# A change to a kernel

A Trainium2 kernel in Tile. Each change is traced through the code before it is run; then its result is given, and at the end why.

## The inputs

From the reference program:

~~~python
D_MODEL = 1024
BATCH = 1
SEQ = 1024
DEPTH = 1
N_HEADS = 8
HEAD_DIM = 64
V_DIM = 2 * HEAD_DIM
ATTN_QK = N_HEADS * 2 * HEAD_DIM
ATTN_V = N_HEADS * V_DIM
Q_BLOCK = 128
POOL_WINDOWS = (2, 4, 8, 16)
N_POOL_GROUPS = len(POOL_WINDOWS)
POOL_GROUP_IN = 128
POOL_IN = N_POOL_GROUPS * POOL_GROUP_IN
POOL_GROUP_OUT = D_MODEL // N_POOL_GROUPS
N_BRANCHES = 2
IN_COLS = 2 * ATTN_QK + ATTN_V + POOL_IN + N_BRANCHES * D_MODEL
D_FF = -(-8 * D_MODEL // (3 * 256)) * 256
ALPHA = (2 * DEPTH) ** 0.25
BETA = (8 * DEPTH) ** -0.25
LN_EPS = 1e-5
RMS_EPS = 1e-5
N_MOD = 6
kernel_name = "hybrid_diffattn_multipool_deepnorm_block"
_first_inputs = setup_inputs
_drawn_inputs = setup_inputs
def setup_inputs(seed: int = 0) -> dict:
    key = jax.random.key(seed)
    ks = jax.random.split(key, 20)
    n = jax.random.normal
    f32 = jnp.float32
    L, D = DEPTH, D_MODEL
    return {
        "x": n(ks[0], (BATCH, SEQ, D), f32),
        "c": n(ks[1], (BATCH, D), f32),
        "w_ada": n(ks[2], (L, D, N_MOD * D), f32) * (0.5 * D ** -0.5),
        "b_ada": n(ks[3], (L, N_MOD * D), f32) * 0.01,
        "w_in": n(ks[4], (L, D, IN_COLS), f32) * D ** -0.5,
        "lambda_q1": n(ks[5], (L, HEAD_DIM), f32) * 0.1,
        "lambda_k1": n(ks[6], (L, HEAD_DIM), f32) * 0.1,
        "lambda_q2": n(ks[7], (L, HEAD_DIM), f32) * 0.1,
        "lambda_k2": n(ks[8], (L, HEAD_DIM), f32) * 0.1,
        "sub_g": 1.0 + 0.02 * n(ks[9], (L, V_DIM), f32),
        "w_pool": n(ks[10], (L, N_POOL_GROUPS, POOL_GROUP_IN, POOL_GROUP_OUT), f32) * POOL_GROUP_IN ** -0.5,
        "pool_scale": 1.0 + 0.1 * n(ks[11], (L, D), f32),
        "w_out": n(ks[12], (L, D, D), f32) * (BETA * D ** -0.5),
        "ln1_g": 1.0 + 0.02 * n(ks[13], (L, D), f32),
        "ln1_b": 0.02 * n(ks[14], (L, D), f32),
        "w_ffn_in": n(ks[15], (L, D, 2 * D_FF), f32) * D ** -0.5,
        "w_ffn_out": n(ks[16], (L, D_FF, D), f32) * (BETA * D_FF ** -0.5),
        "ln2_g": 1.0 + 0.02 * n(ks[17], (L, D), f32),
        "ln2_b": 0.02 * n(ks[18], (L, D), f32),
    }
def setup_inputs(seed=0):
    import zlib
    import numpy as np
    out = dict(_first_inputs(seed))
    spreads = {}
    factors = {'b_ada': 8.0,
     'lambda_q1': 200.0,
     'lambda_k1': 8.0,
     'lambda_q2': 8.0,
     'lambda_k2': 8.0,
     'sub_g': 46.866,
     'pool_scale': 24.286,
     'ln1_g': 21.752,
     'ln1_b': 21.79,
     'ln2_g': 24.916,
     'ln2_b': 24.381,
     'w_ffn_in': 4.001,
     'w_ffn_out': 3.888}
    for name, (base, spread) in spreads.items():
        noise = np.random.default_rng([zlib.crc32(name.encode()), seed]).standard_normal(out[name].shape)
        drawn = base * np.exp(spread * noise) if base else spread * noise
        out[name] = __import__('jax').numpy.asarray(drawn.astype(out[name].dtype))
    for name, factor in factors.items():
        out[name] = (out[name] * factor).astype(out[name].dtype)
    return out
def setup_inputs(seed=0):
    import zlib
    import numpy as np
    out = dict(_drawn_inputs(seed))
    spreads = {}
    factors = {'sub_g': 2.883, 'ln1_b': 2.696, 'ln2_g': 2.98, 'ln2_b': 2.963}
    for name, (base, spread) in spreads.items():
        noise = np.random.default_rng([zlib.crc32(name.encode()), seed]).standard_normal(out[name].shape)
        drawn = base * np.exp(spread * noise) if base else spread * noise
        out[name] = __import__('jax').numpy.asarray(drawn.astype(out[name].dtype))
    for name, factor in factors.items():
        out[name] = (out[name] * factor).astype(out[name].dtype)
    return out
~~~

## The kernel

This version passes the check below. Parts that the changes do not touch are left out, as marked.

~~~python
import math
from contextlib import ExitStack
import concourse.bass as bass
import concourse.tile as tile
from concourse import mybir
from concourse.masks import make_identity
from concourse._compat import with_exitstack
F32 = mybir.dt.float32
F32R = mybir.dt.float32r
F16 = mybir.dt.float16
I32 = mybir.dt.int32
AF = mybir.ActivationFunctionType
ALU = mybir.AluOpType
PSUM = bass.MemoryType.PSUM
DRAM = bass.MemoryType.DRAM
P = 128
S = 1024
D = 1024
KT = D // P
NH = 8
DH = 64
DFF = 2816
NF = DFF // P
HF = 512
ALPHA = 2.0 ** 0.25
EPS = 1e-5
LAMBDA_INIT = 0.8 - 0.6 * math.exp(0.0)
OSH = 2.0 ** -44
LAM_MAX = 1e26
# ... lines 30 to 36 left out
):
# ... lines 38 to 45 left out
    const = ctx.enter_context(tc.tile_pool(name="const", bufs=1))
    small = ctx.enter_context(tc.tile_pool(name="small", bufs=3))
    big = ctx.enter_context(tc.tile_pool(name="big", bufs=1, reuse_waits="tile"))
    wp = ctx.enter_context(tc.tile_pool(name="wp", bufs=2, reuse_waits="tile"))
    pp = ctx.enter_context(tc.tile_pool(name="pp", bufs=1, space=PSUM))
    dram = ctx.enter_context(tc.tile_pool(name="dram", bufs=1, space=DRAM))
    def ps_s(nm):
        return pp.tile([P, 1024], F32, tag="s", bufs=2, name=nm)
    def ps_g(nm):
        return pp.tile([P, HF], F32, tag="x", bufs=4, name=nm)
    def ps_tr(nm):
        return pp.tile([P, 4, P], F32, tag="x", bufs=4, name=nm)
    ps_av = ps_g
    mixD = dram.tile([2, D, S], F32, tag="mixD", name="mixD")
    poolD = dram.tile([D, S], F32, tag="poolD", name="poolD")
    x1D = dram.tile([S, D], F32, tag="x1D", name="x1D")
    woD = dram.tile([D, D], F32, tag="woD", name="woD")
    midD = dram.tile([2, NF, P, HF], F32, tag="midD", name="midD")
    ident = const.tile([P, P], F32, name="ident")
    make_identity(nc, ident)
    ones = const.tile([P, P], F32, name="ones")
    nc.vector.memset(ones, 1.0)
    table = const.tile([P, 1920], F16, name="table")
    cols = const.tile([P, 57], F32, name="cols")
    cact = const.tile([P, KT], F32, name="cact")
    modc = const.tile([P, 48], F32, name="modc")
    psc = const.tile([P, KT], F32, name="psc")
    subc = const.tile([P, 1], F32, name="subc")
    nlam = const.tile([P, 1], F32, name="nlam")
    mhalf = const.tile([P, 4], F32, name="mhalf")
    nc.gpsimd.memset(mhalf, -0.5)
    def rsqrt(y, v, n, nm):
        nc.gpsimd.tensor_tensor(y, v, mhalf[:, 0:n], op=ALU.pow)
    def split(hi, lo, src, eng=None):
        nc.scalar.copy(hi, src)
        (eng or nc.vector).tensor_tensor(lo, src, hi.bitcast(F32), op=ALU.subtract)
    def mm3(ps, lh, ll, rh, rl, start, stop, skip=False):
        nc.tensor.matmul(ps, lh, rh, start=start, stop=False, skip_group_check=skip)
        nc.tensor.matmul(ps, lh, rl, start=False, stop=False, skip_group_check=skip)
        nc.tensor.matmul(ps, ll, rh, start=False, stop=stop, skip_group_check=skip)
    def load_raw(src, nm):
        raw = wp.tile([P, KT, P], F32, tag="raw", bufs=3, name=nm)
        nc.sync.dma_start(raw, src)
        return raw
    def wprep(src, nm, pool=None, pre="w", bufs=2, eng=None):
        raw = load_raw(src, nm + "_r")
        pool = pool or wp
        hi = pool.tile([P, KT, P], F32R, tag=pre + "hi", bufs=bufs, name=nm + "_h")
        lo = pool.tile([P, KT, P], F32R, tag=pre + "lo", bufs=bufs, name=nm + "_l")
        split(hi, lo, raw, eng)
        return hi, lo
    def wcols(w, c0):
        return w[:, c0:c0 + P].rearrange("(k p) c -> p k c", p=P)
    hT_h = big.tile([P, KT, S], F32R, tag="A", name="hT_h")
    hT_l = big.tile([P, KT, S], F32R, tag="B", name="hT_l")
    def proj(w, hf, nm):
        ps = ps_g(nm)
        hi, lo = w
        for k in range(KT):
            mm3(ps, hi[:, k, :], lo[:, k, :],
                hT_h[:, k, hf * HF:(hf + 1) * HF], hT_l[:, k, hf * HF:(hf + 1) * HF],
                k == 0, k == KT - 1)
        return ps
    def ln_stats(src, mv, nm):
        st = small.tile([P, 2, 6], F32, tag="bst", name=nm)
        for i in range(2):
            nc.vector.bn_stats(st[:, i, :], src[:, i * HF:(i + 1) * HF])
        nc.vector.bn_aggr(mv, st)
    def rstd_of(mv, n, nm):
        v = small.tile([P, n], F32, tag="rv%d" % n, name=nm + "_v")
        y = small.tile([P, n], F32, tag="ry%d" % n, bufs=4, name=nm + "_y")
        nc.gpsimd.tensor_scalar(v, mv, EPS, None, op0=ALU.add)
        rsqrt(y, v, n, nm)
        return y
    def norm(dst, src, nm):
        m = small.tile([P, 2], F32, tag="nmv", name=nm + "mv")
        ln_stats(src, m, nm + "st")
        r = rstd_of(m[:, 1:2], 1, nm + "rs")
        nc.vector.tensor_scalar(dst, src, m[:, 0:1], r, op0=ALU.subtract, op1=ALU.mult)
    def norm_affine(z, g, b, nm):
        m = small.tile([P, 2], F32, tag="nmv", name=nm + "mv")
        ln_stats(z, m, nm + "st")
        r = rstd_of(m[:, 1:2], 1, nm + "rs")
        nc.vector.scalar_tensor_tensor(z, z, m[:, 0:1], g, op0=ALU.subtract, op1=ALU.mult)
        nc.vector.scalar_tensor_tensor(z, z, r, b, op0=ALU.mult, op1=ALU.add)
    def finish(t, z, g, b):
        norm_affine(z, g, b, "n1_%d" % t)
        nc.sync.dma_start(x1D[t * P:(t + 1) * P, :], z)
    acc_tiles = {}
    def ada_step(j, k, pool):
        raw = wp.tile([P, D], F32, tag="raw", bufs=3, name="ada_%d_%d" % (j, k))
        nc.sync.dma_start(raw, wada[k * P:(k + 1) * P, j * D:(j + 1) * D])
        if k == 0:
            acc_tiles[j] = pool.tile([P, D], F32, tag="acc", bufs=1, name="acc%d" % j)
            nc.vector.tensor_scalar(acc_tiles[j], raw, cact[:, 0:1], None, op0=ALU.mult)
        else:
            nc.vector.scalar_tensor_tensor(acc_tiles[j], raw, cact[:, k:k + 1], acc_tiles[j],
                                           op0=ALU.mult, op1=ALU.add)
    def ada_fin(j):
        ps = ps_av("adaps%d" % j)
        for k in range(KT):
            nc.tensor.matmul(ps[:, k:k + 1], acc_tiles[j][:, k * P:(k + 1) * P], ones[:, 0:1],
                             start=True, stop=True)
        nc.vector.tensor_tensor(modc[:, j * KT:(j + 1) * KT], ps[:, 0:KT],
                                cols[:, j * KT:(j + 1) * KT], op=ALU.add)
        if j == 4:
            nc.vector.tensor_scalar(modc[:, j * KT:(j + 1) * KT], modc[:, j * KT:(j + 1) * KT],
                                    1.0, None, op0=ALU.add)
    def bcast_cols(ps, colv, n):
        for i in range(n):
            nc.tensor.matmul(ps[:, i * P:(i + 1) * P], colv[:, i:i + 1].to_broadcast((P, P)), ident,
                             start=True, stop=True, is_transpose=True)
    def bcast_row2(dst, j, banks):
        for i in range(2):
            bcast_cols(banks[i], modc[:, j * KT + 4 * i:j * KT + 4 * i + 4], 4)
            nc.scalar.copy(dst[:, i * HF:(i + 1) * HF], banks[i])
    def bcast_row(dst, j):
        for i in range(2):
            ps = ps_g("bps%d_%d" % (j, i))
            bcast_cols(ps, modc[:, j * KT + 4 * i:j * KT + 4 * i + 4], 4)
            nc.scalar.copy(dst[:, i * HF:(i + 1) * HF], ps)
    batch = [("u", 3, 3072 + 3 * P), ("u", 2, 3072 + 2 * P), ("q", 0, 0)]
    wb = {}
    with tc.tile_pool(name="pre", bufs=1, reuse_waits="tile") as pre:
        stage = pre.tile([P, P], F32, name="stage")
        stc = pre.tile([KT, P], F32, name="stc")
# ... lines 172 to 176 left out
        def ada_load(g):
            for nm, c0 in (("sc", D), ("sh", 0)):
                raw = pre.tile([P, KT, 256], F32, tag="x", bufs=6, name="r%s%d" % (nm, g))
                nc.sync.dma_start(raw, wada[:, c0 + g * 256:c0 + (g + 1) * 256].rearrange("(k p) c -> p k c", p=P))
                ada[nm, g] = raw
        xt = []
        for i in range(4):
            t = pre.tile([P, 2, D], F32, tag="x", bufs=6, name="x%d" % i)
# ... lines 185 to 190 left out
        ctanh = pre.tile([P, KT], F32, name="ctanh")
# ... lines 192 to 194 left out
        nT = pre.tile([P, KT, S], F32, name="nT")
        mv = [pre.tile([P, 2, 2], F32, tag="mv", bufs=4, name="mv%d" % b) for b in range(4)]
        rs = {}
        def x_stats(b):
            for i in range(2):
                ln_stats(xt[2 * b + i], mv[b][:, i, :], "xs%d" % (2 * b + i))
            rs[b] = rstd_of(mv[b][:, :, 1], 2, "rsx%d" % b)
        def x_norm(b):
            for i in range(2):
                ti = 2 * b + i
                nc.vector.tensor_scalar(xt[ti], xt[ti], mv[b][:, i, 0:1], rs[b][:, i:i + 1],
                                        op0=ALU.subtract, op1=ALU.mult)
                ps = ps_s("xtr%d" % ti).rearrange("p (a b) -> p a b", b=P)
                for k in range(KT):
                    nc.tensor.matmul(ps[:, k, :], xt[ti][:, k * P:(k + 1) * P], ident,
                                     start=True, stop=True, is_transpose=True)
                nc.scalar.copy(nT[:, :, ti * P:(ti + 1) * P], ps)
        accs, rows, psms = {}, {}, {}
        def ada_gemv(g, nms=("sc", "sh")):
            for nm in nms:
                accs[nm, g] = pre.tile([P, 256], F32, tag="a" + nm, bufs=2, name="a%s%d" % (nm, g))
            for kk in range(KT):
                for nm in nms:
                    raw, a = ada[nm, g], accs[nm, g]
                    if kk == 0:
                        nc.vector.tensor_scalar(a, raw[:, 0, :], cact[:, 0:1], None, op0=ALU.mult)
                    else:
                        nc.vector.scalar_tensor_tensor(a, raw[:, kk, :], cact[:, kk:kk + 1], a,
                                                       op0=ALU.mult, op1=ALU.add)
        def ada_gemv_pe(g, nm):
            ps = ps_g("gps%d" % g)
            for k in range(KT):
                nc.tensor.matmul(ps[0:1, 0:256], cact[:, k:k + 1], ada[nm, g][:, k, :],
                                 start=k == 0, stop=k == KT - 1)
            rows[nm, g] = pre.tile([1, 256], F32, tag="row", bufs=2, name="row%d" % g)
            nc.scalar.copy(rows[nm, g], ps[0:1, 0:256])
        def ada_cols(g, nms=("sc", "sh")):
            if g not in psms:
                psms[g] = ps_g("psm%d" % g)
            for nm in nms:
                for q in range(2):
                    o = psms[g][:, 2 * (nm == "sh") + q:2 * (nm == "sh") + q + 1]
                    qs = slice(q * P, (q + 1) * P)
                    if (nm, g) in rows:
                        nc.tensor.matmul(o, rows[nm, g][:, qs], ident[0:1, 0:1],
                                         start=True, stop=True, is_transpose=True)
                    else:
                        nc.tensor.matmul(o, accs[nm, g][:, qs], ones[:, 0:1], start=True, stop=True)
        def ada_h(g):
            psm = psms[g]
            ks = slice(2 * g, 2 * g + 2)
            kt_ = slice(KT + 2 * g, KT + 2 * g + 2)
            nc.vector.scalar_tensor_tensor(modc[:, kt_], psm[:, 0:2], 1.0, cols[:, kt_], op0=ALU.add, op1=ALU.add)
            nc.vector.tensor_tensor(modc[:, ks], psm[:, 2:4], cols[:, ks], op=ALU.add)
        def h_tile(k, eng=None):
            hfp = pre.tile([P, S], F32, tag="hf", bufs=2, name="hf%d" % k)
            nc.scalar.activation(hfp, nT[:, k, :], AF.Identity, bias=modc[:, k:k + 1],
                                 scale=modc[:, KT + k:KT + k + 1])
            split(hT_h[:, k, :], hT_l[:, k, :], hfp, eng)
        pb = {("u", 3): ps_s("pbu3"), ("u", 2): ps_s("pbu2")}
        pq = []
        def batch_mm(g0, n0=0, n1=6, step=1):
            if not pq:
                pq.extend((ps_g("pbq0"), ps_g("pbq1")))
            for k, (nm, g, _) in [(k, b) for k in (2 * g0, 2 * g0 + 1) for b in batch][n0:n1:step]:
                for hf in range(2):
                    cs = slice(hf * HF, (hf + 1) * HF)
                    ps = pq[hf] if nm == "q" else pb[nm, g][:, cs]
                    mm3(ps, wb[nm, g][0][:, k, :], wb[nm, g][1][:, k, :],
                        hT_h[:, k, cs], hT_l[:, k, cs], k == 0, k == KT - 1)
        def new_w(tag, nm, pool=wp, bufs=2):
            return pool.tile([P, KT, P], F32R, tag=tag, bufs=bufs, name=nm)
        def batch_w(n, raw):
            nm, gg, _ = batch[n]
            wb[nm, gg] = tuple(new_w(tg, "wb%d%s" % (n, tg), *((wp, 2) if n < 2 else (pre, 1))) for tg in ("whi", "wlo"))
            nc.scalar.copy(wb[nm, gg][0], raw)
        def batch_lo(n, raw):
            hi, lo = wb[batch[n][0:2]]
            nc.gpsimd.tensor_tensor(lo, raw, hi.bitcast(F32), op=ALU.subtract)
        def distances(i):
            it = pre.tile([P, 960], I32, tag="hf", bufs=2, name="it%d" % i)
            tf = pre.tile([P, 960], F32, tag="hf", bufs=2, name="tf%d" % i)
            nc.gpsimd.iota(it, pattern=[[-1, 960]], base=896 - 960 * i, channel_multiplier=1)
            nc.gpsimd.tensor_copy(tf, it)
            return tf
        def distances_end(i, tf):
            nc.vector.scalar_tensor_tensor(table[:, i * 960:(i + 1) * 960], tf, -1.0, tf,
                                           op0=ALU.mult, op1=ALU.min)
# ... lines 283 to 346 left out
        lamv = pre.tile([P, 4, DH], F32, name="lamv")
# ... lines 348 to 352 left out
        lp = pre.tile([P, 2, DH], F32, name="lp")
        l4 = lamv.rearrange("p (a b) d -> p a b d", b=2)
        nc.vector.tensor_tensor(lp, l4[:, :, 0, :], l4[:, :, 1, :], op=ALU.mult)
        le = pre.tile([P, 2], F32, name="le")
# ... lines 357 to 361 left out
    vec, pol = nc.vector.tensor_tensor, nc.gpsimd.tensor_tensor
    zs, s1_, s2_, n2_, pt_, hf_ = {}, {}, {}, {}, {}, {}
    def stats_of(src, nm):
        st = small.tile([P, 2, 6], F32, tag="bst", name=nm + "st")
        for i in range(2):
            nc.vector.bn_stats(st[:, i, :], src[:, i * HF:(i + 1) * HF])
        return stats_end(st, nm)
    def stats_end(st, nm):
        m = small.tile([P, 2], F32, tag="smv", bufs=8, name=nm + "mv")
        r = small.tile([P, 1], F32, tag="srs", bufs=8, name=nm + "rs")
        nc.vector.bn_aggr(m, st)
        nc.gpsimd.tensor_scalar(r, m[:, 1:2], EPS, None, op0=ALU.add)
        rsqrt(r, r, 1, nm)
        return m, r
    def affine(z, st, g, b):
        m, r = st
        nc.vector.scalar_tensor_tensor(z, z, m[:, 0:1], g, op0=ALU.subtract, op1=ALU.mult)
        nc.vector.scalar_tensor_tensor(z, z, r, b, op0=ALU.mult, op1=ALU.add)
    tcol = lambda t: slice((t % 4) * P, (t % 4 + 1) * P)
    def turn(t, n2):
        pt = []
        if t == 7:
            p8 = ps_s("m2_7t")
            pt = [p8[:, k * P:(k + 1) * P] for k in range(KT)]
        else:
            for q in range(2):
                p4 = ps_tr("m2_%dt%d" % (t, q))
                pt += [p4[:, i, :] for i in range(4)]
        for k in range(KT):
            nc.tensor.matmul(pt[k], n2[:, k * P:(k + 1) * P], ident, start=True, stop=True, is_transpose=True)
        return pt
    def modulate(dst, pt):
        for k in range(KT):
            nc.scalar.activation(dst[:, k, :], pt[k], AF.Identity,
                                 bias=modc[:, 24 + k:25 + k], scale=modc[:, 32 + k:33 + k])
    def S2(t):
        s2_[t] = stats_of(zs[t], "m2_%d" % t)
    def N(t):
        n2_[t] = zs[t] if t < 4 else cp.tile([P, D], F32, tag="n2", bufs=2, name="m2_%dn" % t)
        m, r = s2_[t]
        nc.vector.tensor_scalar(n2_[t], zs[t], m[:, 0:1], r, op0=ALU.subtract, op1=ALU.mult)
    def T(t):
        pt_[t] = turn(t, n2_[t])
    def M(t):
        hf_[t] = hr[:, :, tcol(t)] if t > 3 else zs[t].rearrange("p (a b) -> p a b", b=P)
        modulate(hf_[t], pt_[t])
    with ExitStack() as ctx2:
        at1 = ctx2.enter_context(tc.tile_pool(name="at1", bufs=1, reuse_waits="tile"))
        kd, qd, vt, gate = {}, {}, {}, {}
        def evac_q(h, hf, ps):
            sc = 2.0 ** (h - 2)
            for m in range(2):
                r = slice(m * DH, (m + 1) * DH)
                o = slice((1 - m) * DH, (2 - m) * DH)
                t = at1.tile([P, 2, HF], F32R, tag="qd%d" % m, bufs=3, name="q%d_%d_%d" % (h, hf, m))
                nc.scalar.mul(t[r, 0, :], ps[r, :], sc)
                nc.vector.scalar_tensor_tensor(t[r, 1, :], ps[r, :], sc, t[r, 0, :].bitcast(F32),
                                               op0=ALU.mult, op1=ALU.subtract)
                nc.sync.dma_start(t[o].bitcast(F32), t[r].bitcast(F32))
                qd[h, hf, m] = t
        def evac_k(h, hf, ps):
            cs = slice(hf * HF, (hf + 1) * HF)
            for m in range(2):
                if hf == 0:
                    kd[h, m] = at1.tile([P, S], F32R, tag="kd%d" % m, bufs=2, name="k%d_%d" % (h, m))
                t = kd[h, m]
                r = slice(m * DH, (m + 1) * DH)
                o = slice((1 - m) * DH, (2 - m) * DH)
                nc.scalar.copy(t[r, cs], ps[r, :])
                nc.vector.tensor_tensor(t[o, cs], ps[r, :], t[r, cs].bitcast(F32), op=ALU.subtract)
        def evac_v(h, hf, ps):
            if hf == 0:
                vt[h] = (at1.tile([P, KT, P], F32R, tag="vh", name="vh%d" % h),
                         at1.tile([P, KT, P], F32R, tag="vl", name="vl%d" % h))
            vT = at1.tile([P, HF], F32, tag="vT", name="vT%d_%d" % (h, hf))
            nc.scalar.copy(vT, ps)
            pt = ps_g("vtr%d_%d" % (h, hf))
            for i in range(4):
                nc.tensor.matmul(pt[:, i * P:(i + 1) * P], vT[:, i * P:(i + 1) * P], ident,
                                 start=True, stop=True, is_transpose=True)
            ks = slice(4 * hf, 4 * hf + 4)
            split(vt[h][0][:, ks, :], vt[h][1][:, ks, :], pt.rearrange("p (a b) -> p a b", b=P))
        pool_on_right = tc.tile_pool(name="pl", bufs=1, side="right", reuse_waits="tile")
        with pool_on_right as pl:
            u, pc = {}, {}
            def u_evac(g, srcs):
                u[g] = pl.tile([P, S + 16], F32, tag="u", bufs=3, name="u%d" % g)
                nc.vector.memset(u[g][:, 0:8], 0.0)
                nc.vector.memset(u[g][:, S + 8:S + 16], 0.0)
                for hf in range(2):
                    nc.scalar.copy(u[g][:, 8 + hf * HF:8 + (hf + 1) * HF], srcs[hf])
            def window(g):
                hw = 1 << g
                ug = u[g]
                cur = pl.tile([P, S + 16], F32, tag="wa", name="wa%d" % g)
# ... lines 457 to 459 left out
                for lev in range(g):
                    nxt = pl.tile([P, S + 16], F32, tag="wb" if lev % 2 == 0 else "wa", name="w%d_%d" % (g, lev))
# ... lines 462 to 467 left out
                ed = small.tile([P, 16], F32, tag="ed", bufs=2, name="ed%d" % g)
# ... lines 469 to 476 left out
                ph = pl.tile([P, S], F32R, tag="ph", name="ph%d" % g)
                pll = pl.tile([P, S], F32R, tag="pl", name="pl%d" % g)
# ... lines 479 to 481 left out
            def wpool(g):
                wr = pl.tile([P, 256], F32, tag="wr", name="wr%d" % g)
                nc.sync.dma_start(wr, w_pool[0, g])
                wh = pl.tile([P, 256], F32R, tag="wh", name="wph%d" % g)
                wl = pl.tile([P, 256], F32R, tag="wl", name="wpl%d" % g)
                split(wh, wl, wr)
                wpl[g] = (wh, wl)
            def pool_mm(g):
                wh, wl = wpl[g]
                ph, pll = pc[g]
                for m in range(2):
                    mi = 2 * g + m
                    for hf in range(2):
# ... lines 495 to 498 left out
                        po_ = pl.tile([P, HF], F32, tag="po", bufs=3, name="po%d_%d" % (mi, hf))
# ... lines 500 to 526 left out
        at = ctx2.enter_context(tc.tile_pool(name="at2", bufs=1, reuse_waits="tile"))
        def evac_gate(which, h, hf, ps):
            if hf == 0:
                gate[which, h] = at.tile([P, S], F32, tag="gate%s" % which, name="g%s%d" % (which, h))
            nc.scalar.activation(gate[which, h][:, hf * HF:(hf + 1) * HF], ps, AF.Tanh, scale=0.5)
        def scores(h, j, zt):
# ... lines 533 to 535 left out
            for m in range(2):
# ... lines 537 to 544 left out
                t = at.tile([P, S], F32, tag="s%d" % m, bufs=2, name="e%d_%d_%d" % (h, j, m))
                nm = small.tile([P, 1], F32, tag="nm", bufs=6, name="nm%d_%d_%d" % (h, j, m))
# ... lines 547 to 551 left out
            c1 = small.tile([P, 1], F32, tag="c1", bufs=4, name="c1_%d_%d" % (h, j))
# ... lines 553 to 556 left out
        def transposes(h, j, a, aT):
            js = slice((j % 2) * P, (j % 2 + 1) * P)
            for q in range(2):
                pt = ps_tr("at%d_%d_%d" % (h, j, q))
                for i in range(4):
                    kt = 4 * q + i
                    nc.tensor.matmul(pt[:, i, :], a[:, kt * P:(kt + 1) * P], ident,
                                     start=True, stop=True, is_transpose=True)
                split(aT[0][:, 4 * q:4 * q + 4, js], aT[1][:, 4 * q:4 * q + 4, js], pt)
        def av(h, g, aT, o_sb, sq):
            ps = ps_av("av%d_%d" % (h, g))
            vh, vl = vt[h]
            for k in range(KT):
                mm3(ps[:, 0:256], vh[:, k, :], vl[:, k, :], aT[0][:, k, :], aT[1][:, k, :],
                    k == 0, k == KT - 1)
            gs = slice((g % 2) * 256, (g % 2 + 1) * 256)
            nc.scalar.copy(o_sb[:, gs], ps[:, 0:256])
            nc.scalar.activation(sq[:, gs], ps[:, 0:256], AF.Square, scale=OSH)
        def rms(h, hf, sq, zt):
# ... lines 576 to 580 left out
            ms = small.tile([P, 4], F32, tag="ms", name=nm + "s")
            nc.scalar.copy(ms, ps[:, 0:4])
            zz = small.tile([P, 4], F32, tag="zz", name=nm + "z")
            v = small.tile([P, 4], F32, tag="zv", name=nm + "v")
            mk = small.tile([P, 4], F32, tag="zm", name=nm + "m")
            f = small.tile([P, 4], F32, tag="zf", name=nm + "f")
# ... lines 587 to 598 left out
        def mix(h, hf, o_sb, f):
            cs = slice(hf * HF, (hf + 1) * HF)
            nm = "mx%d_%d" % (h, hf)
            pt = at.tile([P, HF], F32, tag="pt", bufs=1, name=nm + "p")
# ... lines 603 to 609 left out
            if h == NH - 1 and hf == 1:
                mh = at.tile([P, KT, 256], F32R, tag="aTh", name=nm + "h")
                mh = mh.rearrange("p a b -> p (a b)")[:, 0:S].rearrange("p (a b) -> p a b", a=2)
            else:
                mh = at.tile([P, 2, HF], F32R, tag="mh", name=nm + "h")
# ... lines 615 to 622 left out
        def prep(key, c0):
            if key[1] < NH and key not in wts:
                wts[key] = wprep(wcols(win, c0), "w%s%d" % key)
        def run(key, hf, ev):
            if key[1] < NH:
                ev(key[1], hf, proj(wts[key], hf, "p%s%d_%d" % (key + (hf,))))
# ... lines 629 to 631 left out
        def wo_scale(k):
            if k == 0:
                ypart["g1r"] = at.tile([P, D], F32, tag="acc", name="g1r")
                bcast_row(ypart["g1r"], 2)
            ks = slice(k * P, (k + 1) * P)
            raw = wp.tile([P, D], F32, tag="raw", bufs=3, name="wos%d" % k)
            nc.sync.dma_start(raw, wo[ks, :])
            nc.gpsimd.tensor_tensor(raw, raw, ypart["g1r"], op=ALU.mult)
            nc.sync.dma_start(woD[ks, :], raw)
        def wo_prep(k):
            if k == 0:
                ypart["w"] = (big.tile([P, KT, D], F32R, tag="A", name="wo_h"),
                              big.tile([P, KT, D], F32R, tag="B", name="wo_l"))
            raw = wp.tile([P, D], F32, tag="raw", bufs=3, name="wor%d" % k)
            nc.sync.dma_start(raw, woD[k * P:(k + 1) * P, :])
            split(ypart["w"][0][:, k, :], ypart["w"][1][:, k, :], raw, nc.gpsimd)
        def out_load(t, mt):
            ts_ = slice(t * P, (t + 1) * P)
            nk = KT - 1 if t < 6 else KT
            for a in range(2):
                nc.sync.dma_start(mt[a][:, 0:nk, :].bitcast(F32),
                                  mixD[a, 0:nk * P, ts_].rearrange("(k p) s -> p k s", p=P))
        def out_mm(t, mt, ps=None, hfs=(0, 1)):
            ps = ps_s("y%d" % t) if ps is None else ps
            mt = [[m[:, k, :] for k in range(KT)] for m in mt]
            if t < 6:
                for a in range(2):
                    mt[a][KT - 1] = ypart["mh" if t < 4 else "mh1"][:, a, t % 4 * P:(t % 4 + 1) * P]
            for hf in hfs:
                cs = slice(hf * HF, (hf + 1) * HF)
                for k in range(KT):
                    mm3(ps[:, cs], mt[0][k], mt[1][k],
                        ypart["w"][0][:, k, cs], ypart["w"][1][:, k, cs], k == 0, k == KT - 1)
            return ps
        def out_res(t, ps, z, xr=None):
            if xr is None:
                xr = wp.tile([P, D], F32, tag="raw", bufs=3, name="xr%d" % t)
            nc.sync.dma_start(xr, x2[t * P:(t + 1) * P, :])
            nc.vector.scalar_tensor_tensor(z, xr, ALPHA, ps, op0=ALU.mult, op1=ALU.add)
        def ln_rows():
            t = at.tile([P, 2, D], F32, tag="aTl", name="ln1r")
            nc.sync.dma_start(t[:, 0, :], ln1_g[0:1, :].to_broadcast((P, D)))
            nc.sync.dma_start(t[:, 1, :], ln1_b[0:1, :].to_broadcast((P, D)))
            ypart["ln1"] = (t[:, 0, :], t[:, 1, :])
        mts = {}
        def early_load(t):
            if t == 0 or t == 4:
                mt = [at1.tile([P, KT, P], F32R, tag="kd%d" % a, bufs=2, name="mt%d_%d" % (t, a)) for a in range(2)]
            elif t == 1 or t == 5:
                mt = [at1.tile([P, KT, P], F32R, tag="qd%d" % a, bufs=3, name="mt%d_%d" % (t, a)) for a in range(2)]
            else:
                mt = [at.tile([P, KT, P], F32R, tag="s%d" % a, bufs=2, name="mt%d_%d" % (t, a)) for a in range(2)]
            mts[t] = mt
            out_load(t, mt)
        def early(t):
            ps = out_mm(t, mts[t])
            zs[t] = wp.tile([P, D], F32, tag="whi" if t % 2 == 0 else "wlo", bufs=2, name="z%d" % t)
            out_res(t, ps, zs[t])
        state = {}
        pend_av = []
        def rms_mix(h, hf, part):
            if h < 0:
                return
            o_sb, sq, zt = state[h, hf]
            if part == 0:
                state[h, hf, "f"] = rms(h, hf, sq, zt)
            else:
                mix(h, hf, o_sb, state[h, hf, "f"])
        for h in range(NH):
            if h == 0:
                zt = small.tile([P, 2, 8], F32, tag="zt", bufs=2, name="zt0")
# ... lines 703 to 747 left out
            for j in range(8):
                hf = j // 4
                if j % 4 == 0:
                    o_sb = at.tile([P, HF], F32, tag="o", bufs=2, name="o%d_%d" % (h, hf))
                    sq = at.tile([P, HF], F32, tag="sq", bufs=2, name="sq%d_%d" % (h, hf))
# ... lines 753 to 758 left out
                if j == 7 and not last:
                    zt = small.tile([P, 2, 8], F32, tag="zt", bufs=2, name="zt%d" % n)
                    nxt_a = scores(n, 0, zt)
                if ada_jobs:
                    jj, kk = ada_jobs.pop(0)
                    ada_step(jj, kk, at)
                    if kk == KT - 1:
# ... lines 766 to 768 left out
                if pend_av:
                    av(*pend_av.pop())
                if j % 2 == 0:
                    aT = (at.tile([P, KT, 256], F32R, tag="aTh", name="ah%d_%d" % (h, j)),
                          at.tile([P, KT, 256], F32R, tag="aTl", name="al%d_%d" % (h, j)))
# ... lines 774 to 776 left out
                if last and j == 7:
                    av(*pend_av.pop())
                    for fn in tail_fill:
                        fn()
    hp = ctx.enter_context(ExitStack())
    ffp = hp.enter_context(tc.tile_pool(name="ffp", bufs=1, reuse_waits="tile"))
    h0h = ffp.tile([P, KT, HF], F32R, name="h0h")
    h0l = ffp.tile([P, KT, HF], F32R, name="h0l")
    zxs = ExitStack()
    zxp = zxs.enter_context(tc.tile_pool(name="zx", bufs=1, reuse_waits="tile"))
    zx = zxp.tile([P, 4, D], F32, name="zx")
    evp = hp.enter_context(tc.tile_pool(name="ev", bufs=1, side="right", reuse_waits="tile"))
    hrs = ExitStack()
    hrp = hrs.enter_context(tc.tile_pool(name="hr", bufs=1, side="right", reuse_waits="tile"))
    hr = hrp.tile([P, KT, HF], F32, name="hr")
    b11 = (h0h[:, 0:4, :], h0l[:, 0:4, :])
    b21 = (h0h[:, 4:8, :], h0l[:, 4:8, :])
    BR = 4
    chain = {}
    def prod(ps, w, x, start, stop):
        for k in range(4):
            mm3(ps, w[0][:, k, :], w[1][:, k, :], x[0][:, k, :], x[1][:, k, :],
                start and k == 0, stop and k == 3, True)
    def first_w(f, rawg, eng=None):
        w = (wp.tile([P, KT, P], F32R, tag="whi", bufs=2, name="wg%d_h" % f),
             wp.tile([P, KT, P], F32R, tag="wlo", bufs=2, name="wg%d_l" % f))
        split(*w, rawg, eng)
        return w
    def first_mm(f, w):
        a = ps_g("fa%d" % f)
        bc = ps_s("fb%d" % f)
        prod(a, [o[:, 0:4, :] for o in w], b11, True, False)
        prod(bc[:, 0:HF], [o[:, 4:8, :] for o in w], b21, True, True)
        chain[f] = (a, None, bc)
    def first_cp(f):
        a, _, bc = chain[f]
        p1 = evp.tile([P, HF], F32, tag="c11", bufs=4, name="p1_%d" % f)
        nc.scalar.copy(p1, a)
        chain[f] = (a, p1, bc)
    def first_add(f, keep):
        a, p1, bc = chain[f]
        nc.vector.tensor_tensor(p1, p1, bc[:, 0:HF], op=ALU.add)
        if not keep:
            chain[f] = (a, p1, None)
    gload = lambda f: load_raw(wcols(wfi, f * P), "rg%d" % f)
    uload = lambda f: load_raw(wcols(wfi, DFF + f * P), "ru%d" % f)
    cps = ExitStack()
    cp = cps.enter_context(tc.tile_pool(name="cp", bufs=1, reuse_waits="tile"))
    l1g = cp.tile([P, D], F32, name="l1g")
    l1b = cp.tile([P, D], F32, name="l1b")
# ... lines 827 to 829 left out
    for t in (6, 7):
        mt[t] = [cp.tile([P, KT, P], F32R, tag="mt%d" % a, bufs=2, name="mt%d_%d" % (t, a)) for a in range(2)]
        out_load(t, mt[t])
    xr = wp.tile([P, D], F32, tag="raw", bufs=3, name="xr4")
    for t in range(4, 8):
        zs[t] = zx[:, t - 4, :]
    y_, w_ = {4: ypart["y4"], 5: ypart["y5"]}, {}
    ops_ = {}
    def rest_w(f, rawg, rawu, step):
        r11, r12, r21, r22 = rawg[:, 0:4, :], rawg[:, 4:8, :], rawu[:, 0:4, :], rawu[:, 4:8, :]
        if step == 0:
            ops_[f] = []
            ops_[f, "s"] = [evp.tile([P, 4, P], F32, tag="st", bufs=2, name="ws%d_%d" % (f, i)) for i in range(2)]
        def op_split(src):
            n = len(ops_[f])
            o = (fp.tile([P, 4, P], F32R, tag="oh", bufs=4, name="oh%d_%d" % (f, n)),
                 fp.tile([P, 4, P], F32R, tag="ol", bufs=4, name="ol%d_%d" % (f, n)))
            split(*o, src)
            ops_[f].append(o)
        sa, sb = ops_[f, "s"]
        if step == 0:
            pol(sa, r21, r22, op=ALU.add)
        elif step == 1:
            vec(sb, sa, r11, op=ALU.subtract)
            op_split(sb)
        elif step == 2:
            op_split(sa)
            pol(sa, r11, r21, op=ALU.subtract)
            vec(sb, r12, sb, op=ALU.subtract)
        elif step == 3:
            op_split(sa)
        elif step == 4:
            op_split(sb)
        else:
            op_split(r22)
    def X3(t, step):
        o11, o21 = [[o.bitcast(F32) for o in cut(b, t)] for b in (b11, b21)]
        x = hr[:, 4:8, tcol(t)]
        e = pol if t < 7 else vec
        if step == 0:
            f4_[t] = ev_tile("h4s%d" % t).rearrange("p (a b) -> p a b", b=P)
            vec(f4_[t], o21[0], tt2[t], op=ALU.subtract)
        elif step == 1:
            e(x, tt2[t], o11[0], op=ALU.subtract)
            e(x, x, o11[1], op=ALU.subtract)
        elif step == 2:
            split(*cut(t3, t), x)
        elif step == 3:
            pol(f4_[t], f4_[t], o21[1], op=ALU.add)
        else:
            split(*cut(t4, t), f4_[t])
    f4_ = {}
    def R(t):
        out_res(t, y_[t], zs[t], xr)
    def S1(t):
        s1_[t] = stats_of(zs[t], "n1_%d" % t)
    def A(t):
        affine(zs[t], s1_[t], l1g, l1b)
        nc.sync.dma_start(x1D[t * P:(t + 1) * P, :], zs[t])
    def H(t, eng=None):
        split(h0h[:, :, tcol(t)], h0l[:, :, tcol(t)], hf_[t], eng)
    def X(t):
        js = tcol(t)
        x12, x22 = hr[:, 0:4, js], hr[:, 4:8, js]
        vec(x12, x12, b11[0][:, :, js].bitcast(F32), op=ALU.subtract)
        vec(x12, x12, b11[1][:, :, js].bitcast(F32), op=ALU.subtract)
    def big_ops():
        oA = big.tile([P, 4, 4, HF], F32R, tag="A", name="oA")
        oB = big.tile([P, 4, 4, HF], F32R, tag="B", name="oB")
        return (oA[:, 0], oA[:, 1]), (oA[:, 2], oA[:, 3]), (oB[:, 0], oB[:, 1]), (oB[:, 2], oB[:, 3])
    cut = lambda o, t: (o[0][:, :, tcol(t)], o[1][:, :, tcol(t)])
    tt2 = {}
    def B22h(t):
        nc.scalar.copy(cut(b22, t)[0], hr[:, 4:8, tcol(t)])
    def B22l(t):
        o = cut(b22, t)
        pol(o[1], hr[:, 4:8, tcol(t)], o[0].bitcast(F32), op=ALU.subtract)
    def X2(t):
        x12, x22 = hr[:, 0:4, tcol(t)], hr[:, 4:8, tcol(t)]
        tt2[t] = x22 if t < 7 else th_tile("t2s").rearrange("p (a b) -> p a b", b=P)
        vec(tt2[t], x22, x12, op=ALU.subtract)
    def X2h(t):
        nc.scalar.copy(cut(t2, t)[0], tt2[t])
    def X2l(t):
        o = cut(t2, t)
        vec(o[1], tt2[t], o[0].bitcast(F32), op=ALU.subtract)
    with tc.manual_schedule(engines={nc.vector.engine, nc.gpsimd.engine, nc.tensor.engine, nc.scalar.engine}):
        R(4); S1(4); S2(3); A(4); N(3); S2(4); N(4)
        y_[6] = out_mm(6, mt[6], None, (0,))
        R(5); S1(5); A(5); S2(5)
        H(0, nc.gpsimd); N(5); H(1, nc.gpsimd)
        T(4); M(4)
        w_[0] = first_w(0, gload(0), nc.gpsimd)
        out_mm(6, mt[6], y_[6], (1,))
        T(3)
        R(6); S1(6); H(2); A(6); X(4); M(3); S2(6); H(3); N(6)
        y_[7] = out_mm(7, mt[7], None, (0,))
        T(5); M(5)
        w_[1] = first_w(1, gload(1), nc.gpsimd)
        X(5)
        out_mm(7, mt[7], y_[7], (1,))
        t2, t3, t4, b22 = big_ops()
        T(6)
        B22h(4); B22h(5); M(6); B22l(4)
        R(7); S1(7); X2(4); X2h(4); B22h(6); B22l(5); B22l(6)
        first_mm(0, w_[0])
        first_cp(0)
        A(7); S2(7); X2(5); X2l(4)
        w_[2] = first_w(2, gload(2), nc.gpsimd)
        first_mm(1, w_[1])
        first_cp(1)
        X2h(5)
        N(7); first_add(0, False); T(7)
        w_[3] = first_w(3, gload(3), nc.gpsimd)
        M(7)
        cps.close()
        zxs.close()
        o1 = hp.enter_context(tc.tile_pool(name="o1", bufs=1, reuse_waits="tile")).tile([P, KT, HF], F32R, name="o1")
        t1 = (o1[:, 0:4, :], o1[:, 4:8, :])
        fp = hp.enter_context(tc.tile_pool(name="fp", bufs=1, reuse_waits="tile"))
        ev_tile = lambda nm: fp.tile([P, HF], F32, tag="ev", bufs=4, name=nm)
        th_tile = lambda nm: fp.tile([P, HF], F32, tag="th", bufs=4, name=nm)
        X(6); X2(6); X2l(5); X2h(6); X3(4, 0); X3(5, 0); X3(6, 0); X2l(6); first_add(1, False)
        rg0, ru0 = gload(0), uload(0)
        rest_w(0, rg0, ru0, 0)
        B22h(7); B22l(7)
        X3(4, 1); X3(5, 1)
        X(7); X2(7); X2h(7)
        rest_w(0, rg0, ru0, 1)
        X2l(7)
        rest_w(0, rg0, ru0, 2)
        X3(6, 1)
        first_mm(2, w_[2])
        first_cp(2)
        for t in range(4, 8):
            split(*cut(t1, t), hr[:, 0:4, tcol(t)])
        first_add(2, False)
        X3(7, 0); X3(7, 1)
        X3(4, 3); X3(5, 3); X3(6, 3); X3(7, 3)
        X3(4, 2); X3(5, 2); X3(6, 2); X3(7, 2)
        first_mm(3, w_[3])
        rest_w(0, rg0, ru0, 3)
        first_cp(3)
        first_add(3, False)
        rest_w(0, rg0, ru0, 4)
        X3(4, 4); X3(5, 4); X3(6, 4); X3(7, 4)
        rest_w(0, rg0, ru0, 5)
    if True:
        def rest_mm(f):
            a, c11, bc = chain.pop(f)
            c = (ps_s("fc%d" % f) if bc is None else bc)[:, HF:]
            ops = ops_.pop(f)
            prod(a, ops[0], t2, False, False)
            u2 = ev_tile("u2_%d" % f)
            nc.scalar.copy(u2, a)
            prod(c, ops[1], t1, True, False)
            p5 = ev_tile("p5_%d" % f)
            nc.scalar.copy(p5, c)
            prod(a, ops[2], t3, False, False)
            nc.vector.tensor_tensor(p5, p5, a, op=ALU.add)
            prod(c, ops[3], b22, False, True)
            nc.vector.tensor_tensor(u2, u2, c, op=ALU.add)
            prod(a, ops[4], t4, False, True)
            for half, (g, u) in enumerate(((c11, a), (u2, p5))):
                th = th_tile("th%d_%d" % (f, half))
                nc.scalar.activation(th, g, AF.Tanh, scale=0.5)
                nc.vector.scalar_tensor_tensor(th, th, 1.0, g, op0=ALU.add, op1=ALU.mult)
                nc.vector.scalar_tensor_tensor(th, th, 0.5, u, op0=ALU.mult, op1=ALU.mult)
                (nc.gpsimd if f == NF - 1 else nc.sync).dma_start(midD[half, f], th)
        for f in range(NF):
            if f > 0:
                rawg, rawu = gload(f), uload(f)
            if f >= BR:
                first_mm(f, first_w(f, rawg))
                first_cp(f)
                first_add(f, True)
            if f > 0:
                for step in range(6):
                    rest_w(f, rawg, rawu, step)
            rest_mm(f)
            if f == 0:
                hrs.close()
    hp.close()
    NK = NF // 2
    mA = big.tile([P, 16, HF], F32, tag="A", name="mA")
    mB = big.tile([P, 16, HF], F32, tag="B", name="mB")
    with tc.tile_pool(name="fo", bufs=1, reuse_waits="tile") as fo:
        m12 = fo.tile([P, NK, HF], F32, name="m12")
        m11, m21 = mA[:, 0:NK, :], mB[:, 0:NK, :]
        opt = lambda tag, nm: fo.tile([P, HF], F32R, tag=tag, bufs=4, name=nm)
        ops0 = (opt("moh", "moh2_0"), opt("mol", "mol2_0"))
        zlo = fo.tile([P, 4, D], F32, name="zlo")
        e3 = fo.tile([P, 4, HF], F32, name="e3")
        wx = fo.tile([P, NK, HF], F32, name="wx")
        m22 = fo.tile([P, NK, HF], F32, name="m22")
# ... lines 1025 to 1031 left out
        for t in range(2):
            s_ = ps_s("ob%d" % t)
            b += [s_[:, 0:HF], s_[:, HF:]]
        def wblock(i, j, p, n):
            return wfo[(i * NK + p) * P:(i * NK + p + n) * P, j * HF:(j + 1) * HF].rearrange("(f p) c -> p f c", p=P)
        def mload(dst, half, k0, cuts, q):
            for p, e in zip(cuts, cuts[1:]):
                q.dma_start(dst[:, p:e, :], midD[half, k0 + p:k0 + e].rearrange("f p c -> p f c"))
        raws, ops, src = {}, {(2, 0): (ops0, None)}, {}
        def wload(q, p, i, j):
            n = min(2, NK - p)
            r = wp.tile([P, 2, HF], F32, tag="raw", bufs=3, name="w%d_%d" % (q, p))
            nc.sync.dma_start(r[:, 0:n, :], wblock(i, j, p, n))
            raws[q, p] = r[:, 0:n, :]
        WSRC = {2: (1, 0), 1: (0, 0), 6: (1, 1), 3: (1, 1), 7: (0, 0)}
        def loads(q, k):
            if k % 2 == 0 and q in WSRC:
                wload(q, k, *WSRC[q])
        def sums(q, k):
# ... lines 1051 to 1064 left out
            elif q == 6:
                pol(m11_, m21_, m11_, op=ALU.subtract)
                vec(x, w, x, op=ALU.subtract)
                r = m11_, x
            elif q == 3:
# ... lines 1070 to 1080 left out
        def splits(q, k):
            nm = "%d_%d" % (q, k)
            m = ops0 if (q, k) == (2, 0) else (opt("moh", "moh" + nm), opt("mol", "mol" + nm))
            w = wp.tile([P, 2, HF], F32R, tag=("whi", "wlo")[cnt[0] % 2], bufs=2, name="wo" + nm)
            cnt[0] += 1
            split(m[0], m[1], src[q, k][0])
            split(w[:, 0, :], w[:, 1, :], src[q, k][1])
            ops[q, k] = (m, w)
        def x1load(t, cs, xr):
            nc.sync.dma_start(xr, x1D[t * P:(t + 1) * P, cs])
            return xr
        def residual(z, c, cs, xr):
            vec(z, c, g2r[:, cs], op=ALU.mult)
            nc.vector.scalar_tensor_tensor(z, xr, ALPHA, z, op0=ALU.mult, op1=ALU.add)
        def shift(st):
            m, r = st
            nm = small.tile([P, 1], F32, tag="snm", bufs=4, name="nmr")
            pol(nm, m[:, 0:1], r, op=ALU.mult)
            nc.gpsimd.tensor_scalar(nm, nm, -1.0, None, op0=ALU.mult)
            return m, r, nm
        def norm_act(z, st):
            nc.scalar.activation(z, z, AF.Identity, bias=st[2], scale=st[1])
        def gain_pool(z, cs):
            pol(z, z, l2g[:, cs], op=ALU.mult)
            pol(z, z, l2b[:, cs], op=ALU.add)
        def zl(t):
            residual(zlo[:, t, lo_], zlo[:, t, lo_], lo_, x1load(t, lo_, xr[:, t % 2 * HF:t % 2 * HF + HF]))
        def zr(t):
            residual(zlo[:, t, hi_], zlo[:, t, hi_], hi_, x1load(t, hi_, xr[:, t % 2 * HF:t % 2 * HF + HF]))
            st_[t] = shift(stats_of(zlo[:, t, :], "n2_%d" % t))
        def zn(t):
            norm_act(zlo[:, t, :], st_[t])
        def zo(t):
            gain_pool(zlo[:, t, :], slice(0, D))
            nc.sync.dma_start(out2[t * P:(t + 1) * P, :], zlo[:, t, :])
        bst = {}
        def c22(t):
            z = zhi[:, t, hi_]
            residual(z, z, hi_, m11[:, 4 + t, :])
            bst[t] = e3[:, t, 0:12].rearrange("p (a b) -> p a b", b=6)
            nc.vector.bn_stats(bst[t][:, 1, :], z)
        def last_stats(t):
            z = zhi[:, t, lo_]
            residual(z, a[t], lo_, m11[:, t, :])
            nc.vector.bn_stats(bst[t][:, 0, :], z)
        def last_norm(t):
            st_[4 + t] = stats_end(bst[t], "n2_%d" % (4 + t))
            if t < 3:
                st_[4 + t] = shift(st_[4 + t])
        def last_half(t, cs, ap):
            z = zhi[:, t, cs]
            if ap:
                norm_act(z, st_[4 + t])
                gain_pool(z, cs)
            else:
                affine(z, st_[4 + t][0:2], l2g[:, cs], l2b[:, cs])
            (nc.scalar if cs is hi_ else nc.sync).dma_start(out2[(4 + t) * P:(5 + t) * P, cs], z)
        st_ = {}
        def chunk(dst, half, k0, p, e, q):
            q.dma_start(dst[:, p:e, :], midD[half, k0 + p:k0 + e].rearrange("f p c -> p f c"))
        def t4_load():
            for p, e in ((0, 4), (4, NK)):
                nc.sync.dma_start(m21[:, p:e, :], wblock(1, 0, p, e - p))
        def t4_sum(k):
            pol(m21[:, k, :], m21[:, k, :], wx[:, k, :], op=ALU.subtract)
        xh = [xr[:, 0:HF], xr[:, HF:]]
        hooks = {}
        def hook(q, k, fn, *args):
            hooks.setdefault((q, k), []).append((fn, args))
        hook(2, 4, bcast_row2, g2r, 5, a[2:4])
        for k, (p, e) in ((1, (0, 4)), (5, (4, NK))):
            hook(1, k, chunk, m21, 1, 0, p, e, nc.gpsimd)
            hook(1, k, chunk, m22, 1, NK, p, e, nc.gpsimd)
        hook(1, 6, nc.sync.dma_start, l2g, ln2_g[0:1, :].to_broadcast((P, D)))
        hook(1, 6, nc.sync.dma_start, l2b, ln2_b[0:1, :].to_broadcast((P, D)))
# ... lines 1156 to 1169 left out
        def evac(q, t):
            lo, hi = zlo[:, t, lo_], zlo[:, t, hi_]
            if q == 2:
                nc.scalar.copy(lo, b[t])
            elif q == 1:
                vec(lo, lo, a[t], op=ALU.add)
# ... lines 1176 to 1201 left out
        def go(q, k, t):
            m, w = ops[q, k]
            ts_ = slice(t * P, (t + 1) * P)
            acc = b if q in (2, 5, 3) else a
            mm3(acc[t], m[0][:, ts_], m[1][:, ts_], w[:, 0, :], w[:, 1, :],
                q in first_ and k == 0, q in final and k == NK - 1, True)
# ... lines 1208 to 1240 left out
_INS = ['x', 'c', 'w_ada', 'b_ada', 'w_in', 'lambda_q1', 'lambda_k1', 'lambda_q2', 'lambda_k2', 'sub_g',
        'w_pool', 'pool_scale', 'w_out', 'ln1_g', 'ln1_b', 'w_ffn_in', 'w_ffn_out', 'ln2_g', 'ln2_b']
_OUTS = [((1, 1024, 1024), 'float32')]
def kernel(**inputs):
# ... lines 1245 to 1251 left out
    for name in _INS:
        a = _np.ascontiguousarray(inputs[name])
        arrays[f"in_{name}_dram"] = a
        args.append(nc.dram_tensor(f"in_{name}_dram", a.shape, _mybir.dt.from_np(a.dtype), kind="ExternalInput").ap())
    for i, (shape, dtype) in enumerate(_OUTS):
        dt = _mybir.dt.from_np(_np.dtype(dtype))
        args.append(nc.dram_tensor(f"out_{i}_dram", shape, dt, kind="ExternalOutput").ap())
# ... lines 1259 to 1264 left out
~~~

## The check

Each version is built for the chip and then run in the instruction-level simulator with its race detector on. The run must end, and the outputs must be finite and agree with the reference within bounds. A version can fail by a data race, a semaphore race, a deadlock, NaN or inf, wrong values, a read of memory that it has not written, or a refusal by the build. The simulator fills memory that was never written with NaN and refuses most reads of bytes that still belong to an earlier tile. Tile gives a tile its slot at its first write; tiles of one tag take their slots in the order in which the code first writes them, while other ready work may be reordered; a deadlock over slots is found when the kernel is built.

## Change 1, to the kernel above

~~~diff
--- before.py
+++ after.py
@@ -913,6 +913,30 @@
     def X2l(t):
         o = cut(t2, t)
         vec(o[1], tt2[t], o[0].bitcast(F32), op=ALU.subtract)
+    def rest_a(f):
+        a, c11, bc = chain[f]
+        c = (ps_s("fc%d" % f) if bc is None else bc)[:, HF:]
+        prod(a, ops_[f][0], t2, False, False)
+        u2 = ev_tile("u2_%d" % f)
+        nc.scalar.copy(u2, a)
+        prod(c, ops_[f][1], t1, True, False)
+        p5 = ev_tile("p5_%d" % f)
+        nc.scalar.copy(p5, c)
+        chain[f] = a, c, c11, u2, p5
+    def rest_b(f):
+        a, c, c11, u2, p5 = chain.pop(f)
+        ops = ops_.pop(f)
+        prod(a, ops[2], t3, False, False)
+        vec(p5, p5, a, op=ALU.add)
+        prod(c, ops[3], b22, False, True)
+        vec(u2, u2, c, op=ALU.add)
+        prod(a, ops[4], t4, False, True)
+        for half, (g, u) in enumerate(((c11, a), (u2, p5))):
+            th = th_tile("th%d_%d" % (f, half))
+            nc.scalar.activation(th, g, AF.Tanh, scale=0.5)
+            nc.vector.scalar_tensor_tensor(th, th, 1.0, g, op0=ALU.add, op1=ALU.mult)
+            nc.vector.scalar_tensor_tensor(th, th, 0.5, u, op0=ALU.mult, op1=ALU.mult)
+            (nc.gpsimd if f == NF - 1 else nc.sync).dma_start(midD[half, f], th)
     with tc.manual_schedule(engines={nc.vector.engine, nc.gpsimd.engine, nc.tensor.engine, nc.scalar.engine}):
         R(4); S1(4); S2(3); A(4); N(3); S2(4); N(4)
         y_[6] = out_mm(6, mt[6], None, (0,))
@@ -970,45 +994,25 @@
         first_mm(3, w_[3])
         rest_w(0, rg0, ru0, 3)
         first_cp(3)
+        rest_a(0)
         first_add(3, False)
         rest_w(0, rg0, ru0, 4)
         X3(4, 4); X3(5, 4); X3(6, 4); X3(7, 4)
         rest_w(0, rg0, ru0, 5)
-    if True:
-        def rest_mm(f):
-            a, c11, bc = chain.pop(f)
-            c = (ps_s("fc%d" % f) if bc is None else bc)[:, HF:]
-            ops = ops_.pop(f)
-            prod(a, ops[0], t2, False, False)
-            u2 = ev_tile("u2_%d" % f)
-            nc.scalar.copy(u2, a)
-            prod(c, ops[1], t1, True, False)
-            p5 = ev_tile("p5_%d" % f)
-            nc.scalar.copy(p5, c)
-            prod(a, ops[2], t3, False, False)
-            nc.vector.tensor_tensor(p5, p5, a, op=ALU.add)
-            prod(c, ops[3], b22, False, True)
-            nc.vector.tensor_tensor(u2, u2, c, op=ALU.add)
-            prod(a, ops[4], t4, False, True)
-            for half, (g, u) in enumerate(((c11, a), (u2, p5))):
-                th = th_tile("th%d_%d" % (f, half))
-                nc.scalar.activation(th, g, AF.Tanh, scale=0.5)
-                nc.vector.scalar_tensor_tensor(th, th, 1.0, g, op0=ALU.add, op1=ALU.mult)
-                nc.vector.scalar_tensor_tensor(th, th, 0.5, u, op0=ALU.mult, op1=ALU.mult)
-                (nc.gpsimd if f == NF - 1 else nc.sync).dma_start(midD[half, f], th)
-        for f in range(NF):
-            if f > 0:
-                rawg, rawu = gload(f), uload(f)
-            if f >= BR:
-                first_mm(f, first_w(f, rawg))
-                first_cp(f)
-                first_add(f, True)
-            if f > 0:
-                for step in range(6):
-                    rest_w(f, rawg, rawu, step)
-            rest_mm(f)
-            if f == 0:
-                hrs.close()
+    for f in range(NF):
+        if f > 0:
+            rawg, rawu = gload(f), uload(f)
+        if f >= BR:
+            first_mm(f, first_w(f, rawg))
+            first_cp(f)
+            first_add(f, True)
+        if f > 0:
+            for step in range(6):
+                rest_w(f, rawg, rawu, step)
+            rest_a(f)
+        rest_b(f)
+        if f == 0:
+            hrs.close()
     hp.close()
     NK = NF // 2
     mA = big.tile([P, 16, HF], F32, tag="A", name="mA")
~~~

### Trace

1. Hunks in the diff's order.
- Hunk 1 adds `rest_a(f)` and `rest_b(f)`, the two halves of the old `rest_mm`. They touch PSUM `a` (tag `x`, 4 slots), `c` (tag `s`, 2 slots), fp tag `ev` (4 slots) for `u2` and `p5`, tag `th`, `ops_`, `chain`, and the DRAM tile `midD`.
- Hunk 2 puts `rest_a(0)` inside the `manual_schedule` block, after `first_cp(3)` and before `first_add(3, False)`, `rest_w(0, rg0, ru0, 4)`, the four `X3(t, 4)` and `rest_w(0, rg0, ru0, 5)`.
- Hunk 2 also removes `rest_mm`. The loop now calls `rest_a(f)` for f > 0 and `rest_b(f)` for every f.

2. Names and shapes. Are `ps_s`, `ev_tile`, `th_tile`, `t1`, `t2`, `t3`, `t4`, `b22` bound when the halves run? `t2, t3, t4, b22 = big_ops()`, `t1 = (o1[...])` and both lambdas come earlier in the block, and the closures read them at call time. `chain[0]` is `(a, p1, None)` after `first_add(0, False)`, so its three-way unpacking works. `rest_a` then stores five items and `rest_b` unpacks five. Nothing calls `first_add(0, ...)` after that. Names close.

3. Operands of `rest_a(0)`. It uses `ops_[0][0]` and `ops_[0][1]`. `rest_w` step 1 appends `op_split(sb)` as item 0, step 2 appends `op_split(sa)` as item 1, and step 3 appends item 2. All three are issued before `rest_a(0)`. `t2` is written by `X2h` and `X2l` for t = 4 to 7, the last being `X2l(7)`. `t1` is written by the `split(*cut(t1, t), ...)` loop over 4 to 7. Every byte read has an earlier writer.

4. PSUM tag `s`. `first_mm(3, ...)` takes `fb3`, still live because `first_add(3, False)` comes after `rest_a(0)`. `fc0` is the next tile of the tag. Can it get a slot? `fb2` has its last reader in `first_add(2, False)`, issued on VectorE well before. With two slots, `fb3` holds one and `fc0` takes the other once that add is done. TensorE has nothing that the add waits for afterwards. This place is free of a cycle.

5. PSUM tag `x`. `a` of chain 0 is `fa0`; `fa1`, `fa2` and `fa3` hold the other three slots, and `rest_a` allocates none. The accumulation into `a` continues with start False, as in the old order: `prod(a, ops_[f][0], t2, False, False)`. `c` begins with start True on `[:, HF:]`, the second 2 KiB bank of its tile, so clearing the bits there leaves the first half's bank alone. The PSUM page says that a first matmul clears only the bank that it writes. Sound.

6. Tag `oh`/`ol`, 4 slots. Steps 1 to 4 of `rest_w(0, ...)` take four slots. Step 5 takes the first again, after `prod(a, ops_[0][0], ...)`. That product is now issued on TensorE ahead of step 5, and depends on nothing in step 5. No cycle from this tag by itself.

7. Tag `ev`, 4 slots: `ev_tile = lambda nm: fp.tile([P, HF], F32, tag="ev", bufs=4, name=nm)`. Who holds the slots when `rest_a(0)` asks for `u2_0`?
- `X3(t, 0)` runs `f4_[t] = ev_tile("h4s%d" % t)...` followed by a VectorE write. It is called for t = 4, 5, 6, and later for 7.
- First writes in order: `h4s4` slot 0, `h4s5` slot 1, `h4s6` slot 2, `h4s7` slot 3. All four are full.
- `X3(t, 3)` adds in place with `pol(f4_[t], f4_[t], o21[1], op=ALU.add)`, so the tiles stay live.
- The last readers are in `X3(t, 4)`: `split(*cut(t4, t), f4_[t])`, which is `nc.scalar.copy(hi, src)` and a VectorE subtract that reads `src` and `hi`.

8. The first request beyond four is `u2_0`, first written by `nc.scalar.copy(u2, a)` in `rest_a(0)`. It needs a freed slot, the earliest being that of `h4s4`, which needs both reads of `X3(4, 4)`. Where is `X3(4, 4)` in the ScalarE order? After it: `first_cp(3)`, `rest_a(0)` with the copies to `u2_0` and `p5_0`, `rest_w(0, ..., 4)` copy, then `X3(4, 4)` copy.

9. Might the scheduler move `X3(4, 4)`'s copy ahead of the copy to `u2_0`? The whole stretch is inside `with tc.manual_schedule(engines={nc.vector.engine, nc.gpsimd.engine, nc.tensor.engine, nc.scalar.engine})`, which names ScalarE and VectorE, so their instructions are to keep the written order. The Trainium skill's PSUM page also has ScalarE's and VectorE's queues as strict FIFO, so the chip cannot pass one over the other either.

10. The circle, followed by hand: ScalarE's copy to `u2_0` waits for the release of `h4s4`. That release waits for ScalarE's copy in `X3(4, 4)` and for the VectorE subtract that needs its result. That ScalarE copy sits behind the copy to `u2_0`. No other `ev` tile can free a slot sooner: `h4s5`, `h4s6` and `h4s7` end in `X3(5, 4)`, `X3(6, 4)` and `X3(7, 4)`, later still. The old code asked for `u2_0` only in `rest_mm(0)`, after the block, when all four splits were already ahead of it.

11. Remaining places. For f ≥ 4, `first_add(f, True)` keeps `bc`, so `c` is its upper half. For f = 1 to 3 `fc` is a new tile. `rest_a(f)` directly followed by `rest_b(f)` repeats the old instruction sequence, with `vec` the same VectorE call. `hrs.close()` still follows `rest_b(0)`; the reads of `hr` are earlier. For f = 21 the DMA choice is unchanged. Nothing more.

12. Weighing. Data, PSUM groups and indices hold. The four-slot `ev` tag, asked for a fifth tile ahead of the readers that free the first four on the same ordered ScalarE queue, cannot advance. This is certain under the fixed order and is met at build, before any value is computed. The forecast is a deadlock over slots. The remaining doubt is whether the manual block holds ScalarE strictly to the written order.

Verdict before the run: it deadlocks (chance of passing: 4 in 100).

### Result

The version deadlocked.

~~~text
DeadlockException: Deadlock detected!
Tile rg2_8858 (needed by I-8859, InstDMACopy from kernel.py::88) is waiting for a slot of tag 'raw' of pool 'wp' (bufs=3); all of that tag's slots are held by rg1_8751, ru0_8540, ru1_8753.
Tile u2_0_8668 (needed by I-8669, InstTensorCopy from kernel.py::921) is waiting for a slot of tag 'ev' of pool 'fp' (bufs=4); all of that tag's slots are held by h4s4_8530, h4s5_8532, h4s6_8534, h4s7_8607.
Tile ws1_1_8756 (needed by I-8758, InstTensorTensor from kernel.py::853) is waiting for a slot of tag 'st' of pool 'ev' (bufs=2); all of that tag's slots are held by ws0_1_8543, ws1_0_8755.
If the tiles on a line above must be live at the same time, raise bufs= for their tag or give some of them another tag.
  line 1263, in kernel: with _tile.TileContext(nc) as tc:
~~~

## Trying a fix

Step 10 found this: `u2_0` waits for tag `ev` (bufs=4), held by `h4s4` to `h4s7`; the `raw` and `st` lines follow from it. `u2_0` and `p5_0` need two freed slots, so `X3(4, 4)` and `X3(5, 4)` must precede `rest_a(0)`; no extra space needed.

~~~diff
--- before.py
+++ after.py
@@ -995,8 +995,9 @@
         rest_w(0, rg0, ru0, 3)
         first_cp(3)
+        X3(4, 4); X3(5, 4)
         rest_a(0)
         first_add(3, False)
         rest_w(0, rg0, ru0, 4)
-        X3(4, 4); X3(5, 4); X3(6, 4); X3(7, 4)
+        X3(6, 4); X3(7, 4)
         rest_w(0, rg0, ru0, 5)
     for f in range(NF):
~~~

The two moved splits read `h4s4` and `h4s5`, completed by the earlier `X3(4, 3)` and `X3(5, 3)`, and write `t4`, already allocated. Their releases give `u2_0` and `p5_0` slots without any later instruction. `rest_a(0)` then lets `rest_w(0, rg0, ru0, 5)` reuse the first `oh` and `ol` slots. Counts and space stay as they were. The remaining risk is a circle in left-out code or a second hidden fault, which looks small. Chance of passing: 93 in 100.

The patched version passed the check.

The run confirms that two freed `ev` slots before `rest_a(0)` suffice; the patched version was not run on a chip. The patch cures the fault. The copies to `u2_0` and `p5_0` now queue behind two splits. "must precede `rest_a(0)`" is too strong: `X3(5, 4)` need only precede the first write of `p5_0`, and more slots, if they fit, would serve too.

## Why change 1 failed

A tile's first write needs a free slot of its tag, and a slot is freed only after the last accesses of the tile that holds it, here the reads in `X3(t, 4)`. Under `manual_schedule` those reads cannot overtake a blocked write ahead of them in the block on the same engine, where `engines` names that engine. Before the change, `rest_mm(0)` stood after the block, so its copy to `u2_0` was not ahead of any `X3(t, 4)` in the block's written order.

On a chip. The build stops while the instructions are being ordered, so no program exists and nothing reaches a chip.

The trace in hindsight. Steps 7, 8 and 10 decided it, and the message bears them out. Step 9 read the meaning of `manual_schedule` from its `engines` argument, a guess about the builder. The deadlock agrees with it, and so does the patched version, which passes with only the order of two calls changed; that answers the doubt left open in step 12.

The trace did not foresee the waiting lines for `raw` and `st`. They are likely downstream: `ru0` and `ws0_1` are still to be read by `rest_w(0, rg0, ru0, 5)` and `rest_w(0, rg0, ru0, 4)`, both behind the blocked copy.

To carry over. When a call is moved earlier within, or into, a block whose engines keep the written order, count the live tiles of each tag that it requests. Where they fill the slots, check that the reads which free a slot do not wait, through an engine's order or through data, for the first write of the new tile.
